# A change to a kernel

A Trainium2 kernel in raw Bass. Each change is traced through the code before it is run; then its result is given, and at the end why.

## The inputs

From the reference program:

~~~python
D_MODEL = 1024
BATCH = 1
SEQ = 128
DEPTH = 2
DEC_BATCH = 1
DEC_SEQ = 256
PAST_LEN = 128
GRID_W = 64
EPS = 1e-6
NEG_BIG = -1e30
ATTN_QBLK = 128
A_HEADS = 4
A_DIM = 32
ROPE_BASE = 10000.0
B_HEADS = 4
B_DK = 64
B_DV = 64
B_CHUNK = 32
C_HEADS = 4
C_DIM = 64
NA_WIN_H = 8
NA_WIN_W = 16
NA_QW = 16
NA_KW = NA_QW + NA_WIN_W
D_GROUPS = 4
D_GROUP_DIM = 64
A_W = A_HEADS * 2 * A_DIM
B_KW = B_HEADS * B_DK
B_VW = B_HEADS * B_DV
C_W = C_HEADS * C_DIM
D_W = D_GROUPS * D_GROUP_DIM
MIX_W = A_W + B_VW + C_W + D_W
PROJ_SPLITS = (A_W, A_W, A_W, B_KW, B_KW, B_KW, B_VW, B_VW, C_W, C_W, C_W, D_W)
PROJ_W = 3 * A_W + 3 * B_KW + 2 * B_VW + 3 * C_W + D_W
N_EXPERTS = 16
N_GROUPS = 4
TOP_K = 2
D_EXPERT = 512
kernel_name = "hybrid_dit_prefix_step"
_drawn_inputs = setup_inputs
def setup_inputs(seed: int = 0) -> dict:
    key = jax.random.key(seed)
    ks = jax.random.split(key, 26)
    f32 = jnp.float32
    nrm = lambda k, shape, s: jax.random.normal(k, shape, f32) * s
    return {
        "x_prompt": nrm(ks[0], (BATCH, SEQ, D_MODEL), 1.0),
        "x_sample": nrm(ks[1], (DEC_BATCH, DEC_SEQ, D_MODEL), 1.0),
        "cache_diff_k": nrm(ks[2], (DEC_BATCH, DEPTH, A_HEADS, PAST_LEN, 2 * A_DIM), 1.0),
        "cache_diff_v": nrm(ks[3], (DEC_BATCH, DEPTH, A_HEADS, PAST_LEN, 2 * A_DIM), 1.0),
        "cache_na_k": nrm(ks[4], (DEC_BATCH, DEPTH, C_HEADS, PAST_LEN, C_DIM), 1.0),
        "cache_na_v": nrm(ks[5], (DEC_BATCH, DEPTH, C_HEADS, PAST_LEN, C_DIM), 1.0),
        "state_hgrn": nrm(ks[6], (DEC_BATCH, DEPTH, 2, B_HEADS, B_DK, B_DV), 0.5),
        "c": nrm(ks[7], (DEC_BATCH, D_MODEL), 1.0),
        "c_ctx": nrm(ks[8], (D_MODEL,), 1.0),
        "norm1_g": 1.0 + nrm(ks[9], (DEPTH, D_MODEL), 0.05),
        "norm2_g": 1.0 + nrm(ks[10], (DEPTH, D_MODEL), 0.05),
        "ada_w": nrm(ks[11], (DEPTH, D_MODEL, 6 * D_MODEL), 0.5 * D_MODEL ** -0.5),
        "ada_b": nrm(ks[12], (DEPTH, 6 * D_MODEL), 0.02),
        "w_in": nrm(ks[13], (DEPTH, D_MODEL, PROJ_W), D_MODEL ** -0.5),
        "w_out": nrm(ks[14], (DEPTH, MIX_W, D_MODEL), MIX_W ** -0.5),
        "diff_lambda": nrm(ks[15], (DEPTH, 4, A_DIM), 0.1),
        "diff_subln_g": 1.0 + nrm(ks[16], (DEPTH, 2 * A_DIM), 0.05),
        "hgrn_lb_logits": nrm(ks[17], (DEPTH, 2, B_KW), 0.5),
        "hgrn_norm_g": 1.0 + nrm(ks[18], (DEPTH, B_DV), 0.05),
        "na_rpb": nrm(ks[19], (DEPTH, C_HEADS, 2 * NA_WIN_H - 1, 2 * NA_WIN_W - 1), 0.5),
        "router_w": nrm(ks[20], (D_MODEL, N_EXPERTS), D_MODEL ** -0.5),
        "router_b": nrm(ks[21], (N_EXPERTS,), 0.01),
        "moe_w_gate": nrm(ks[22], (DEPTH, N_EXPERTS, D_MODEL, D_EXPERT), D_MODEL ** -0.5),
        "moe_w_up": nrm(ks[23], (DEPTH, N_EXPERTS, D_MODEL, D_EXPERT), D_MODEL ** -0.5),
        "moe_w_down": nrm(ks[24], (DEPTH, N_EXPERTS, D_EXPERT, D_MODEL), D_EXPERT ** -0.5),
        "final_norm_g": 1.0 + nrm(ks[25], (D_MODEL,), 0.05),
    }
def setup_inputs(seed=0):
    import zlib
    import numpy as np
    out = dict(_drawn_inputs(seed))
    spreads = {}
    factors = {'state_hgrn': 8.0, 'hgrn_norm_g': 4.049}
    for name, (base, spread) in spreads.items():
        noise = np.random.default_rng([zlib.crc32(name.encode()), seed]).standard_normal(out[name].shape)
        drawn = base * np.exp(spread * noise) if base else spread * noise
        out[name] = __import__('jax').numpy.asarray(drawn.astype(out[name].dtype))
    for name, factor in factors.items():
        out[name] = (out[name] * factor).astype(out[name].dtype)
    return out
~~~

## The kernel

This version passes the check below. Parts that the changes do not touch are left out, as marked.

~~~python
import math
from contextlib import ExitStack
import numpy as np
import concourse.bass as bass
from concourse import mybir
F32 = mybir.dt.float32
U32 = mybir.dt.uint32
ALU = mybir.AluOpType
ACT = mybir.ActivationFunctionType
AX = mybir.AxisListType.X
P = 128
D = 1024
KC = D // P
L = 2
NT = 3
# ... lines 16 to 20 left out
NE = 16
FE = 512
FC = FE // P
BANKS = 8
# ... lines 25 to 37 left out
EXP_PER_BODY = 4
CAP = 96
SMALL = 64
FIXED = 2
CAPS = [CAP, CAP, SMALL, CAP] + [SMALL, CAP, SMALL, CAP] * 2 + [SMALL] * 4
RANKS = NE - FIXED
NLARGE = CAPS[FIXED:].count(CAP)
RANK_OF = [CAPS[FIXED:at].count(CAPS[at]) + (0 if CAPS[at] == CAP else NLARGE) for at in range(FIXED, NE)]
MAXOV = 9
QT = 32
NOWHERE = 1 << 20
# ... lines 49 to 56 stand in the diff
    if kind == "gate_rows":
        return sum(1 if c == CAP else 2 for c in CAPS[:e])
    if kind == "small":
        return sum(c == SMALL for c in CAPS[:e])
    return sum(c == CAP for c in CAPS[:e]) if kind in LARGE_ONLY else e
def use_of(kind, i, es):
    if isinstance(i, int):
        return uses_before(kind, i * EXP_PER_BODY + es)
    per_body = uses_before(kind, 2 * EXP_PER_BODY) - uses_before(kind, EXP_PER_BODY)
    return i * per_body + (uses_before(kind, EXP_PER_BODY + es) - per_body)
def cap_of(i, es):
    return CAPS[i * EXP_PER_BODY + es] if isinstance(i, int) else CAPS[EXP_PER_BODY + es]
# ... lines 69 to 81 left out
for l in range(L):
    for blk, slot in list(zip(PRE[l], MIX_SLOTS[l])) + [(("expert", l, q), expert_slot(q)) for q in range(3 * NE)]:
# ... lines 84 to 86 left out
MOD_BANK = 7
assert all(j % 4 == n % 4 for n, (_, j) in enumerate(MOD_ORDER))
assert 3 * NE % ESLOTS == 0 and 3 * EXP_PER_BODY % ESLOTS == 0
ISSUE = []
for l in range(L):
    early = [("expert", l, q) for q in range(2)]
# ... lines 93 to 95 left out
    ISSUE.append(body + [("expert", l, q) if isinstance(q, int) else q for q in late_blocks] + [("expert", l, q) for q in range(4, 3 * NE)])
# ... lines 97 to 109 left out
def group(l, j):
    return MOD_ORDER.index((l, j)) // 4
def dense_jobs(l, what):
    kind = what[0]
    if kind in ("cq", "ck", "cvdu"):
# ... lines 115 to 128 left out
def layer_jobs(l):
# ... lines 130 to 149 left out
    jobs += [("pos", l), ("cnt", l), ("lst", l)]
    return jobs
def place_jobs():
    place, n, uses = {}, 0, [0] * BANKS
    for l in range(L):
        for job in layer_jobs(l):
            b = n % MOD_BANK
            uses[b] += 1
            place[job] = (b, uses[b])
            n += 1
        if AHEAD[l]:
            b = EJOBS.index("u")
            uses[b] += 1
            place[("mod", group(*AHEAD[l][-1]))] = (b, uses[b])
        for b, kind in enumerate(EJOBS):
            place[(kind, l)] = (b, uses[b] + 1)
            uses[b] += uses_before(kind, NE) - (kind == "dn0")
# ... lines 167 to 172 stand in the diff
            place[("cm", l, n_cm // 2, n_cm % 2)] = (b, uses[b])
    return place
def hybrid_step(nc, x_prompt, x_sample, cache_diff_k, cache_diff_v, cache_na_k, cache_na_v, state_hgrn, ada_w, ada_b,
                w_in, w_out, diff_lambda, diff_subln_g, hgrn_norm_g, router_w, router_b, moe_w_gate, moe_w_up,
                moe_w_down, final_norm_g, params, rpb_pad, consts, masks, slots0, outs):
    y_prompt, y_sample, new_diff_k, new_diff_v, new_na_k, new_na_v, new_state = outs
    place = place_jobs()
    with ExitStack() as ctx:
# ... lines 181 to 184 left out
        ring = sb("ring", [P, SLOTS, BLK])
        x = sb("x", [P, NT, D])
        extra = sb("extra", [P, ESLOTS - SLOTS, BLK])
        gate = sb("gate", [P, 2, D])
        big = sb("big", [P, 7168])
        dbuf = sb("dbuf", [P, 2 * DCOLS])
        bbuf = sb("bbuf", [P, 3852])
# ... lines 192 to 203 left out
        lst = sb("lst", [P, NE, 4], U32)
# ... lines 205 to 212 left out
        def carve(buf, at, *shape):
            names = "abcde"[:len(shape)]
            v = buf[:, at:at + int(np.prod(shape))]
            if len(shape) == 1:
                return v
            return v.rearrange(f"p ({' '.join(names)}) -> p {' '.join(names)}", **dict(zip(names, shape)))
# ... lines 219 to 230 left out
        xn = carve(big, 0, NT, D)
        htok = carve(big, 0, NT, D)
        xov = carve(big, 0, D)
        ybuf = carve(big, NT * D, 2, D)
        sS = carve(big, NT * D + 2 * D, FE)
        zb = carve(big, NT * D + 2 * D + FE, FE)
        sU = carve(big, NT * D + 2 * D + 2 * FE, FE)
        def by_chunk(v):
            return v.rearrange("p (c q) -> p q c", c=FC)
        def in_rows(v):
            return v.rearrange("p (q c) -> p q c", c=FC)
        def hidden_half(t, b):
            return htok[:, t, :].rearrange("p (k q a) -> p q k a", k=KC, q=KC)[:, 4 * b:4 * b + 4]
# ... lines 244 to 250 stand in the diff
        junk = carve(big, 2 * NT * D, D)
        qT = carve(bbuf, 0, HP, T)
        kT = carve(bbuf, HP * T, 2, HP, T)
        C2 = carve(bbuf, 3 * HP * T, HP, NT, 258)
        inplace = carve(bbuf, 20 * P, 2 * NT, CAP)
        record = carve(bbuf, 20 * P + 2 * NT * CAP, 2 * NT, 3, NE)
        moved_lists = carve(bbuf, 0, RANKS, 3, RANKS)
        lists = carve(bbuf, 3 * RANKS * RANKS, 3 * NE)
        picked = carve(bbuf, 3 * RANKS * RANKS + 3 * NE, RANKS, 3)
# ... lines 260 to 270 left out
        xg = carve(dbuf, 0, 2, D)
        hTg = carve(dbuf, 2 * D, 2, KC, CAP)
        zTg = carve(dbuf, 2 * D + 2 * KC * CAP, FC, CAP)
        def rows_turned(at, cap):
            return carve(dbuf, 2 * D + at * KC * CAP, KC, cap)
        def turned_rows(p, cap):
            return p[:, 0:4 * CAP].rearrange("p (a b) -> p a b", a=4)[:, :, 0:cap]
        def products_turned(cap):
            return carve(dbuf, 2 * D + 2 * KC * CAP, FC, cap)
        last_products = carve(dbuf, 2 * D, FC, SMALL)
        mflat = mprod[:, :, :].rearrange("p a b -> p (a b)")
        rows2 = carve(dbuf, 2 * D + 2 * KC * CAP + FC * CAP, 512)
# ... lines 283 to 305 left out
        places, known = cst(P), cst(2 * NT, 2)
# ... lines 307 to 319 left out
        ss, ms, rs, nt1 = (tmp(24) for _ in range(4))
# ... lines 321 to 334 left out
        def rtr(*shape):
            v = carve(attT[:, :, :].rearrange("p a b -> p (a b)"), rtr_at[0], *shape)
            rtr_at[0] += int(np.prod(shape))
            return v
        h2T = carve(dbuf, 0, KC, T)
        logT = carve(dbuf, KC * T, T)
        diag = carve(bbuf, 0, 4, 4, P)
        scaled = carve(bbuf, 16 * P, 512)
        logit, score, selv = rtr(NT, NE), rtr(NT, NE), rtr(NT, NE)
        eqv, oh1, oh2, rest, slotc = (rtr(NT * 4, 4) for _ in range(5))
# ... lines 345 to 351 stand in the diff
        above = rtr(RANKS, RANKS)
        perm_at = rtr_at[0]
        perm = rtr(RANKS, RANKS)
        mat, mat2 = (carve(attT[:, :, :].rearrange("p a b -> p (a b)"), at, MAXOV, NE) for at in (above_at, perm_at))
        key, erank, over, order, is_late = rtr(RANKS), rtr(NE), rtr(NE), rtr(RANKS), rtr(NE)
        oeid, orow = rtr(MAXOV), rtr(MAXOV)
        m1, m2, gsc, gsel = (rtr(NT * 4) for _ in range(4))
        gm = rtr(NT)
        den = rtr(NT)
        gates = rtr(NT, NE)
        sample_row, sample_half = rtr(NE), rtr(NE)
# ... lines 363 to 371 left out
        d_yr = [[sem(f"expert_rows_landed{t}_{k}") for k in range(2)] for t in range(NT)]
        d_g = [sem(f"gathered{i}") for i in range(2)]
        d_sc = [sem(f"expert_rows_stored{i}") for i in range(2)]
# ... lines 375 to 377 left out
        s_fold, s_rows_out, s_grow = sem("late_rows_gated"), sem("expert_rows_gated"), sem("gates_of_rows_ready")
        sync_passed, pool_passed = sem("sync_passed"), sem("pool_passed")
        ov = [{k: sem(f"ov{l}_{k}") for k in ("weights_landed", "tensor", "vector", "scalar", "list_landed", "gathered", "stored",
                                        "table_cleared", "slots_scattered", "blocks_again", "slots_ready", "table_ready", "vector_step", "gate_step")} for l in range(L)]
        table = nc.dram_tensor("slot_table", (NE * T, 4), U32, kind="Internal").ap()
        hrow = nc.dram_tensor("hidden_rows", (T, D), F32, kind="Internal").ap()
        yrow = nc.dram_tensor("expert_rows", (2 * T, D), F32, kind="Internal").ap()
# ... lines 385 to 398 left out
        def bank(job, i=0):
            b, nth = place[job]
            return b, nth + i
        def begin(pe, job, i=0):
            b, nth = bank(job, i)
            if place[job][1] > 1:
                pe.wait_ge(free[b], nth - 1)
            return ps[:, b, :]
        def place_of(job):
            return ps[:, bank(job)[0], :]
        def ready(eng, job, i=0):
            b, nth = bank(job, i)
            eng.wait_ge(full[b], nth)
            return ps[:, b, :]
        def moved(eng, job, i=0):
            b, nth = bank(job, i)
            eng.wait_ge(free[b], nth)
        def release(eng, ins, job, i=0):
# ... lines 417 to 425 left out
        def block_read(sp, blk):
            if blk[0] == "ada":
                sp.wait_ge(s_rows, MOD_ORDER.index(blk[1:]) + 1)
            elif blk[0] == "expert":
                kind, e = queued(blk[2])
                if (kind, e) == ("dn1", NE - 1):
                    ready(sp, ("dnz", blk[1]))
# ... lines 433 to 446 left out
        def read_by(kind, e):
            if CAPS[e] == CAP:
                return kind
            return "dn0" if kind == "dn1" else "a"
# ... lines 451 to 455 left out
        def exponents(eng, step, l, u):
            t, hp = UNITS[u]
            c2, out = C2[:, hp, t, :], dec[u % 2]
            for n, m in enumerate(LEVELS):
# ... lines 460 to 471 left out
        def gate_of(e):
            at = slice(e, e + 1) if isinstance(e, int) else bass.ds(e, 1)
            return lst[:, at, 2].bitcast(F32)
        def stored(eng, l, i, c):
            n = 16 * ((NE - LATE) // 2 * l + c // 2)
            if isinstance(i, int):
                if n + 16 * (EXP_PER_BODY // 2) * i > 0:
                    eng.wait_ge(d_sc[c % 2], n + 16 * (EXP_PER_BODY // 2) * i)
            else:
                eng.wait_ge(d_sc[c % 2], i * (16 * (EXP_PER_BODY // 2)) + n)
        block = ctx.enter_context(nc.Block())
        @block.sync
        def _(sp):
            sp.dma_start(par[:, :], params).then_inc(d_par, 16)
            def overflow_weights(l):
# ... lines 487 to 489 left out
                with sp.If(n_ov > 0):
                    for q in range(3, ESLOTS):
                        blk = ("expert", l, q)
                        sp.wait_ge(landed[SLOT_OF[blk]], 16 * NTH[blk])
                    sp.wait_ge(o_["table_ready"], 1)
                    with sp.Fori(0, n_ov) as r:
                        e = sp.value_load(ovt[0:1, bass.ds(r + 1, 1)], min_val=0, max_val=NE - 1)
                        for q, view in enumerate((moe_w_gate, moe_w_up, moe_w_down)):
# ... lines 498 to 505 left out
            def expert_block(l, j, landed_):
# ... lines 507 to 514 left out
                sp.dma_start(slot_of(SLOT_OF["expert", l, j]).rearrange("p (k n) -> p k n", k=kc),
                             view[l].rearrange("e (p k) n -> e p k n", p=P)[e_]).then_inc(landed_, 16)
            for l in range(L):
                for i_n, blk in enumerate(ISSUE[l]):
# ... lines 519 to 527 left out
                    elif kind == "expert":
# ... lines 529 to 542 left out
                                     src.rearrange("(k p) n -> p k n", p=P)).then_inc(landed[n], 16)
                moved(sp, ("lst", l))
                sp.wait_ge(s_late, l + 1)
                for s in range(2):
                    for b in range(2):
# ... lines 548 to 554 stand in the diff
                sp.wait_ge(s_y, t + 1)
                sp.dma_start(y_sample[0, (t - 1) * P:t * P] if t else y_prompt[0], xn[:, t, :]).then_inc(d_y, 16)
            sp.wait_ge(d_y, 16 * NT)
            sp.wait_ge(d_out, 16 * 3 * L)
            sp.wait_ge(d_nk, 16 * L)
        @block.gpsimd
        def _(pool):
            n_pool = [0]
            def step(ins):
                n_pool[0] += 1
                ins.then_inc(ch_pool, 1)
                pool.wait_ge(ch_pool, n_pool[0])
# ... lines 567 to 577 left out
            for l in range(L):
                if l:
                    moved(pool, ("ao", l - 1, len(ATT) - 1))
                    block_read(pool, ("expert", l - 1, 3 * NE - 1))
                for n, src in enumerate((cache_diff_k, cache_diff_v, cache_na_k, cache_na_v)):
                    pool.dma_start(cachek[:, n, :, :], src[0, l].rearrange("h p d -> p h d")).then_inc(d_cache, 16)
                for hp in range(HP):
                    for d in range(2):
                        for h2 in range(2):
                            r = slice(64 * h2, 64 * h2 + 64)
# ... lines 588 to 597 left out
                for t in range(2):
# ... lines 599 to 601 left out
                    sn = ropes[:, t, :].unsqueeze(1).broadcast_to([P, 16, 16])
                    step(pool.tensor_tensor(rr[:, :, :, 0], pr[:, :, :, 1], sn, ALU.mult))
                    step(pool.tensor_tensor(rr[:, :, :, 1], pr[:, :, :, 0], sn, ALU.mult))
                    step(pool.tensor_tensor(v, v, ropec[:, t, :].unsqueeze(1).broadcast_to([P, 16, 32]), ALU.mult))
# ... lines 606 to 608 left out
                if l == 0:
                    for rows_, src in ((yrow[0:2 * P], x_prompt[0]), (yrow[2 * P:2 * T], x_sample[0])):
                        pool.dma_start(rows_.rearrange("(p k) d -> p k d", k=2),
                                       src.unsqueeze(1).broadcast_to([src.shape[0], 2, D])).then_inc(d_init, 16)
                    pool.dma_start(skew, rpb_pad.unsqueeze(1).broadcast_to([L * H * RPB_H, GRID_W, RPER])).then_inc(d_skew, 16)
# ... lines 614 to 632 left out
                pool.tensor_tensor(bv3, bv3, namask.unsqueeze(1).broadcast_to([P, 32, GRID_W]), ALU.add).then_inc(s_bias, 1)
# ... lines 634 to 646 left out
                for n, o_ in enumerate((oA, oB)):
# ... lines 648 to 657 left out
                    step(pool.tensor_tensor(heads, heads, rstd.unsqueeze(3).broadcast_to([P, NT, H, 64]), ALU.mult))
                    gain = gsub[:, n, l, :].unsqueeze(1).unsqueeze(1).broadcast_to([P, NT, H, 64])
# ... lines 660 to 666 left out
                def gather(e):
                    cap = CAPS[e]
                    pool.indirect_dma_start(xg[0:cap, e % 2, :], None, hrow, bass.IndirectOffsetOnAxis(lst[0:cap, e, 0:1], 0),
# ... lines 670 to 676 left out
                with pool.If(n_ov > 0):
# ... lines 678 to 686 left out
                    with pool.Fori(0, n_ov) as r:
# ... lines 688 to 694 left out
                        pool.indirect_dma_start(yrow, bass.IndirectOffsetOnAxis(lsto[0:CAP, 1:2], 0), ybuf[0:CAP, 0, :], None,
# ... lines 696 to 698 left out
                for e in range(NE + 1):
                    if e + 2 < NE:
                        ready(pool, ("xt1", l), e)
# ... lines 702 to 706 left out
                    if 0 < e <= NE - LATE:
                        cap = CAPS[e - 1]
                        if cap == CAP:
                            pool.wait_ge(s_rows_out, uses_before("dn1", NE) * l + uses_before("dn1", e))
                        else:
                            moved(pool, ("dn0", l), e - 1)
                        pool.indirect_dma_start(yrow, bass.IndirectOffsetOnAxis(lst[0:cap, e - 1, 1:2], 0), ybuf[0:cap, (e - 1) % 2, :], None,
                                                bounds_check=2 * T - 1, oob_is_err=False).then_inc(d_sc[(e - 1) % 2], 16)
                if l == L - 1:
                    pool.dma_start(fin, final_norm_g.partition_broadcast(P)).then_inc(d_fin, 16)
            pool.wait_ge(d_st, 16 * HP * 2 * L)
        @block.scalar
        def _(act):
            n_act = [0]
            def step(ins):
                n_act[0] += 1
                ins.then_inc(ch_act, 1)
                act.wait_ge(ch_act, n_act[0])
            def apart(ins):
                n_act[0] += 1
                ins.then_inc(ch_act, 1)
            def settled():
                act.wait_ge(ch_act, n_act[0])
            def squares_of(n, t):
                if n:
                    act.wait_ge(s_x, NT * (n - 1) + t + 1)
                elif t == 0:
# ... lines 734 to 736 left out
                act.activation(rs[:, t:t + 1], ss[:, t:t + 1], ACT.Sqrt, scale=1.0 / D, bias=eps).then_inc(s_ss, 1)
# ... lines 738 to 753 left out
            def modulate(l):
                act.wait_ge(s_mod, 2 * l + 1)
                for k in range(1, KC, 2):
                    job = ("hT", 2 * l, k)
                    p = ready(act, job)
                    for s, (a, b) in enumerate(((0, P), (P, T))):
# ... lines 760 to 762 left out
                        if s == 0:
                            apart(ins)
                    release(act, ins, job)
            def modulate_tile(l, t):
# ... lines 767 to 769 left out
                for n in range(4):
# ... lines 771 to 775 left out
                    if n < 3:
                        apart(ins)
# ... lines 778 to 789 left out
            for l in range(L):
# ... lines 791 to 926 left out
                def expert(i, es, first=False, last=False, next_=True):
                    e = i * EXP_PER_BODY + es
                    if not last:
                        p = ready(act, ("a", l), e)
                        if not first:
                            moved(act, *product_of(l, i, es - 1))
                        if cap_of(i, es) == CAP:
                            act.activation(by_chunk(sS)[0:CAP], in_rows(p)[0:CAP], ACT.Silu)
                            release(act, act.activation(by_chunk(sU)[2 * QT:CAP], in_rows(p)[CAP:P], ACT.Copy), ("a", l), e)
                        else:
                            act.activation(by_chunk(sS)[0:SMALL], in_rows(p)[SMALL:P], ACT.Silu).then_inc(s_silu, 1)
                    if not first and (last or next_):
                        p, cap = ready(act, ("zt", l), e - 1), cap_of(i, es - 1)
                        release(act, act.activation(last_products if last else products_turned(cap), turned_rows(p, cap), ACT.Copy), ("zt", l), e - 1)
                    if next_:
                        turned_out(e + 1, (es + 1) % 2, cap_of(i, es + 1))
                    if not last and cap_of(i, es) == CAP:
                        p = ready(act, ("u", l), use_of("u", i, es))
                        act.activation(by_chunk(sU)[0:2 * QT], in_rows(p)[2 * QT:P], ACT.Copy).then_inc(s_half, 1)
                    if not first and next_ and cap_of(i, es - 1) == CAP:
                        p = ready(act, ("dn0", l), e - 1)
                        stored(act, l, i, es - 1)
                        act.activation(ybuf[0:CAP, (es - 1) % 2, 0:512], p[0:CAP], ACT.Copy)
                        release(act, act.activation(ybuf[2 * QT:CAP, (es - 1) % 2, 512:1024], p[CAP:P], ACT.Copy), ("dn0", l), e - 1)
                    if last:
                        act.activation(rneg[:, 0, :], eps, ACT.Sqrt)
# ... lines 953 to 973 left out
        def _(dve):
            n_dve = [0]
            def step(ins):
                n_dve[0] += 1
                ins.then_inc(ch_dve, 1)
                dve.wait_ge(ch_dve, n_dve[0])
            def apart(ins):
                n_dve[0] += 1
                ins.then_inc(ch_dve, 1)
# ... lines 983 to 1025 left out
            def scales(l, which):
# ... lines 1027 to 1030 left out
                dve.tensor_tensor(a, a, g[:, l, :].unsqueeze(2).broadcast_to([P, KC, 2]), ALU.mult).then_inc(s_mod, 1)
# ... lines 1032 to 1054 left out
            def gated(l, b, t):
# ... lines 1056 to 1058 left out
                xs = x[:, t, b * 512:(b + 1) * 512]
# ... lines 1060 to 1129 left out
            for l in range(L):
# ... lines 1131 to 1293 left out
                rankb = rank.unsqueeze(1).broadcast_to([P, NT * 4, 4])
                def first_max(one_hot, values, best, n):
                    rb = rank.unsqueeze(1).broadcast_to([P, n, 4])
                    step(dve.tensor_reduce(best, values, AX, ALU.max))
                    step(dve.tensor_tensor(eqv[:, 0:n, :], values, best.unsqueeze(2).broadcast_to([P, n, 4]), ALU.is_equal))
                    step(dve.tensor_tensor(eqv[:, 0:n, :], eqv[:, 0:n, :], rb, ALU.mult))
                    step(dve.tensor_reduce(gsel[:, 0:n], eqv[:, 0:n, :], AX, ALU.max))
                    step(dve.tensor_tensor(one_hot, eqv[:, 0:n, :], gsel[:, 0:n].unsqueeze(2).broadcast_to([P, n, 4]), ALU.is_equal))
# ... lines 1302 to 1315 left out
                step(dve.tensor_tensor(gates, gates, den.unsqueeze(2).broadcast_to([P, NT, NE]), ALU.mult))
                step(dve.tensor_tensor(record[:, :, 0:2, :], strided(oh1, 0, [NE, 2 * NT], [0, 2], [1, NE]),
                                       known.unsqueeze(3).broadcast_to([P, 2 * NT, 2, NE]), ALU.mult))
                step(dve.tensor_tensor(strided(record, 2 * NE, [3 * NE * NT, 2], [3 * NE, NT], [1, NE]), both,
                                       gates.unsqueeze(1).broadcast_to([P, 2, NT, NE]), ALU.mult))
                p = ready(dve, ("pos", l))
                step(dve.tensor_tensor(tmp3, both, p[:, 0:NT * NE].rearrange("p (t e) -> p t e", t=NT)
                                       .unsqueeze(1).broadcast_to([P, 2, NT, NE]), ALU.mult))
                step(dve.tensor_reduce(place6, tmp3.rearrange("p k t e -> p (k t) e"), AX, ALU.add))
                dve.tensor_tensor(inplace, places[:, 0:CAP].unsqueeze(1).broadcast_to([P, 2 * NT, CAP]),
                                  place6.unsqueeze(2).broadcast_to([P, 2 * NT, CAP]), ALU.is_equal).then_inc(s_inpl, 1)
                release(dve, dve.tensor_tensor(posn, p[:, 0:NT * NE].rearrange("p (t e) -> p t e", t=NT),
                                       erow.unsqueeze(1).broadcast_to([P, NT, NE]), ALU.add), ("pos", l))
# ... lines 1329 to 1331 left out
                step(dve.tensor_tensor(above, key.unsqueeze(1).broadcast_to([P, RANKS, RANKS]), key.unsqueeze(2).broadcast_to([P, RANKS, RANKS]),
                                       ALU.is_gt))
                apart(dve.memset(erank[:, 0:FIXED], 0.0))
                step(dve.tensor_reduce(erank[:, FIXED:NE], above, AX, ALU.add))
                p = ready(dve, ("lst", l))
                dve.tensor_scalar(lst[0:CAP, 0:FIXED, 0], p[0:CAP, 0:FIXED], float(EMPTY), None, ALU.add).then_inc(s_lst, 1)
                release(dve, dve.tensor_copy(lists[0:CAP], p[0:CAP, 0:3 * NE]), ("lst", l))
                step(dve.tensor_scalar(over, erank, float(NLARGE), float(SMALL - CAP), ALU.is_lt, ALU.mult))
                step(dve.scalar_tensor_tensor(out=over, in0=cnt, scalar=-float(SMALL), in1=over, op0=ALU.add, op1=ALU.add))
# ... lines 1341 to 1345 left out
                step(dve.tensor_scalar(lst[0:CAP, 0:FIXED, 1], lists[0:CAP, NE:NE + FIXED], float(EMPTY), None, ALU.add))
                dve.tensor_copy(lst[0:CAP, 0:FIXED, 2].bitcast(F32), lists[0:CAP, 2 * NE:2 * NE + FIXED]).then_inc(s_lst, 1)
                def in_order():
                    step(dve.tensor_tensor(perm, rank_at.unsqueeze(2).broadcast_to([P, RANKS, RANKS]),
                                           erank[:, FIXED:NE].unsqueeze(1).broadcast_to([P, RANKS, RANKS]), ALU.is_equal))
                    step(dve.tensor_tensor(above, perm, eidx[:, FIXED:NE].unsqueeze(1).broadcast_to([P, RANKS, RANKS]), ALU.mult))
# ... lines 1352 to 1355 left out
                    step(dve.tensor_reduce(picked[0:CAP], moved_lists[0:CAP], AX, ALU.add))
                    step(dve.tensor_scalar(lst[0:CAP, FIXED:NE, 0:2], picked[0:CAP, :, 0:2], float(EMPTY), None, ALU.add))
                    dve.tensor_copy(lst[0:CAP, FIXED:NE, 2].bitcast(F32), picked[0:CAP, :, 2]).then_inc(s_perm, 1)
                    dve.wait_ge(s_perm, l + 1)
                def turned_out(e, at, cap):
                    p = ready(dve, ("xt0", l), e)
                    release(dve, dve.tensor_copy(rows_turned(at, cap)[:, 0:4, :], turned_rows(p, cap)), ("xt0", l), e)
                def rows_out(i, es):
                    e, cap, y = i * EXP_PER_BODY + es, cap_of(i, es), ybuf[:, es % 2, :]
                    g = gate_rows[0]
                    gate_rows_of(i, es, g)
                    if cap == CAP:
# ... lines 1368 to 1374 left out
                        moved(dve, ("dn0", l), e)
                        dve.tensor_tensor(y[0:CAP], y[0:CAP], g[0:CAP], ALU.mult).then_inc(s_rows_out, 1)
                        dve.wait_ge(s_rows_out, n_dn + uses_before("dn1", NE) * l + 1)
                    else:
                        p = ready(dve, ("dn0", l), e)
                        stored(dve, l, i, es)
                        dve.tensor_tensor(y[0:SMALL, 0:512], p[0:SMALL], g[0:SMALL, 0:512], ALU.mult)
                        release(dve, dve.tensor_tensor(y[0:SMALL, 512:D], p[SMALL:P], g[SMALL:P, 512:D], ALU.mult), ("dn0", l), e)
                def expert(i, es, first=False, next_=True):
                    e = i * EXP_PER_BODY + es
                    if next_:
                        turned_out(e + 1, (es + 1) % 2, cap_of(i, es + 1))
                    else:
                        p, cap = ready(dve, ("zt", l), e - 1), cap_of(i, es - 1)
                        release(dve, dve.tensor_copy(products_turned(cap), turned_rows(p, cap)), ("zt", l), e - 1)
                    if cap_of(i, es) == SMALL:
                        p = ready(dve, ("a", l), e)
                        dve.wait_ge(s_silu, use_of("small", i, es) + uses_before("small", NE) * l + 1)
                        ready(dve, ("zt", l), e - 1)
                        out, silu = (v.rearrange("p (c q) -> p c q", c=FC)[0:SMALL] for v in (zb, sS))
                        release(dve, dve.scalar_tensor_tensor(out=out, in0=silu, scalar=gate_of(e)[0:SMALL], in1=p.rearrange("p (q c) -> p c q", c=FC)[0:SMALL],
                                                              op0=ALU.mult, op1=ALU.mult), ("a", l), e)
                    else:
                        n_u = use_of("u", i, es)
                        p = ready(dve, ("u", l), n_u)
                        dve.wait_ge(s_half, n_u + uses_before("u", NE) * l + 1)
                        dve.tensor_tensor(sU.rearrange("p (c q) -> p c q", c=FC)[0:2 * QT], sU.rearrange("p (c q) -> p c q", c=FC)[0:2 * QT],
                                          p.rearrange("p (q c) -> p c q", c=FC)[0:2 * QT], ALU.add).then_inc(s_up, 1)
                        dve.wait_ge(s_up, n_u + uses_before("u", NE) * l + 1)
# ... lines 1404 to 1410 stand in the diff
                    parts = ((slice(0, CAP), slice(0, D)),) if cap == CAP else ((slice(0, SMALL), slice(0, 512)), (slice(SMALL, P), slice(512, D)))
                    for n, (r, c) in enumerate(parts):
                        rows, to = sample_row if cap == CAP else sample_half, parts[1 - n][1] if crossed else c
                        dve.scalar_tensor_tensor(out=buf[r, to], in0=gate[r, 1, c], scalar=rows[r, slice(e, e + 1) if isinstance(e, int) else bass.ds(e, 1)],
                                                 in1=gate[r, 0, c], op0=ALU.mult, op1=ALU.add).then_inc(s_grow, 1)
                    dve.wait_ge(s_grow, use_of("gate_rows", i, es) + (uses_before("gate_rows", NE) * l + len(parts)))
# ... lines 1417 to 1423 left out
                with dve.If(n_ov > 0):
# ... lines 1425 to 1432 left out
                    own(dve.tensor_tensor(tmp3, both, posn.unsqueeze(1).broadcast_to([P, 2, NT, NE]), ALU.mult))
# ... lines 1434 to 1436 left out
                    rb = ridx.unsqueeze(2).broadcast_to([P, MAXOV, NE])
                    def over_experts(v):
                        return v.unsqueeze(1).broadcast_to([P, MAXOV, NE])
# ... lines 1440 to 1455 left out
                    with dve.Fori(0, n_ov) as r:
# ... lines 1457 to 1471 left out
                        dve.scalar_tensor_tensor(out=gate_rows[0][0:CAP], in0=gate[0:CAP, 1, :], scalar=sample_row[0:CAP, 0:1],
# ... lines 1473 to 1475 left out
                        sub(dve.tensor_tensor(ybuf[0:CAP, 0, :], ps[0:CAP, 5:7, :].rearrange("p a b -> p (a b)"), gate_rows[0][0:CAP], ALU.mult), 4)
# ... lines 1477 to 1480 left out
                apart(dve.tensor_scalar(sample_row[0:CAP], lst[0:CAP, :, 0], float(P), None, ALU.is_ge))
                for r in (slice(0, SMALL), slice(SMALL, P)):
                    apart(dve.tensor_scalar(sample_half[r], lst[0:SMALL, :, 0], float(P), None, ALU.is_ge))
# ... lines 1484 to 1486 left out
                step(dve.tensor_scalar(is_late, erank, float(RANKS - LATE), None, ALU.is_ge))
                step(dve.tensor_tensor(tmp3, both, is_late.unsqueeze(1).unsqueeze(1).broadcast_to([P, 2, NT, NE]), ALU.mult))
                step(dve.tensor_reduce(kept, tmp3.rearrange("p k t e -> p (k t) e"), AX, ALU.add))
                step(dve.scalar_tensor_tensor(out=kept, in0=place6, scalar=float(CAPS[-1]), in1=kept, op0=ALU.is_lt, op1=ALU.mult))
                dve.tensor_scalar(kept, kept, -1.0, 1.0, ALU.mult, ALU.add).then_inc(s_late, 1)
                dve.wait_ge(s_late, l + 1)
                for n, (t, k) in enumerate(PE_PICKS):
# ... lines 1494 to 1504 stand in the diff
                    for e in range(EXP_PER_BODY):
                        expert(i, e)
                def added(t, k):
                    dve.wait_ge(d_yr[t][k], 16 * (l + 1))
# ... lines 1509 to 1551 stand in the diff
        @block.tensor
        def _(pe):
            def slot(l, kind, j):
                blk = (kind, l, j)
                pe.wait_ge(landed[SLOT_OF[blk]], 16 * NTH[blk])
                return ring[:, SLOT_OF[blk], :].rearrange("p (k n) -> p k n", k=KC)
            def fill(ins, job, i=0):
                ins.then_inc(full[bank(job, i)[0]], 1)
            def matmuls(out, pairs):
                for n, (a, b) in enumerate(pairs):
                    ins = pe.matmul(out, a, b, start=(n == 0), stop=(n == len(pairs) - 1))
                return ins
            def keep_running(n, b=MOD_BANK):
                for _ in range(n):
                    pe.matmul(ps[:, b, :], ident, dftl[:, 0, :], start=True, stop=True)
# ... lines 1567 to 1576 left out
            def mod_turn(q, rows=rows):
                job = ("mod", q)
                p = begin(pe, job)
# ... lines 1580 to 1582 left out
                fill(ins, job)
            def gate_spread(l, which):
                for n in range(4):
                    job = ("gbc", l, which, n // 2, n % 2)
                    p = begin(pe, job)
                    pe.wait_ge(s_diag, 8 * l + 4 * which + n + 1)
                    fill(pe.matmul(p, ones, diag[:, n, :, :].rearrange("p a b -> p (a b)"), start=True, stop=True), job)
            def transposes(job, srcs):
                p = begin(pe, job)
                for n, s in enumerate(srcs):
                    ins = pe.transpose(p[:, n * P:(n + 1) * P], s, ident)
                fill(ins, job)
# ... lines 1595 to 1599 left out
            def hidden_by_tile(n):
# ... lines 1601 to 1604 left out
                for k in range(MOD_BANK):
                    early.append(begin(pe, ("hT", n, k)))
# ... lines 1607 to 1611 left out
                for k in range(MOD_BANK):
                    fill(turned(early[k], k, 2), ("hT", n, k))
                transposes(("hT", n, KC - 1), [xn[:, t, (KC - 1) * P:KC * P] for t in range(NT)])
            def by_token(l, w, job, t, c0, c1):
                p = begin(pe, job)
                fill(matmuls(p[:, 0:c1 - c0], [(hT[:, k, t * P:(t + 1) * P], w[:, k, c0:c1]) for k in range(KC)]), job)
            def by_feature(l, w, job, c):
                p = begin(pe, job)
# ... lines 1620 to 1623 left out
                fill(ins, job)
            pe.wait_ge(s_sc, 1)
            for l in range(L):
                if l == 0:
                    for j, n in zip(ADA_FIRST, (3, 1, 2, 0)):
# ... lines 1629 to 1631 left out
                        keep_running(n, MOD_BANK - 1)
# ... lines 1633 to 1636 left out
                def dense(what):
# ... lines 1638 to 1645 left out
                    if kind == "bo":
# ... lines 1647 to 1653 left out
                        p = begin(pe, job)
# ... lines 1655 to 1895 left out
                def turn(kind, e, srcs):
                    p = begin(pe, (kind, l), e)
                    for n, s in enumerate(srcs):
                        ins = pe.transpose(p[:, n * CAP:(n + 1) * CAP], s, ident[0:CAP, 0:CAP])
                    fill(ins, (kind, l), e)
                def turn_rows(i, es):
                    pe.wait_ge(d_g[es % 2], i * (16 * EXP_PER_BODY // 2) + 16 * (NE // 2 * l + es // 2 + 1))
                    for b in range(2):
                        turn(f"xt{b}", i * EXP_PER_BODY + es, [xg[0:CAP, es % 2, k * P:(k + 1) * P] for k in range(4 * b, 4 * b + 4)])
                def quarter(p, g, a, w, start, stop):
                    return pe.matmul(p[QT * g:QT * (g + 1), :], a, w, start=start, stop=stop, tile_position=(0, QT * g))
                def expert(i, es, first=False, last=False, next_=True):
                    e = i * EXP_PER_BODY + es
                    def block(kind, back, kc):
                        if isinstance(i, int):
                            blk = ("expert", l, queue_place(kind, e - back))
                            pe.wait_ge(landed[SLOT_OF[blk]], 16 * NTH[blk])
                        else:
                            blk = ("expert", l, 3 * (EXP_PER_BODY + es) + {"a": -1, "u": 0, "dn1": 1}[kind])
                            per_body = 3 * EXP_PER_BODY // ESLOTS
                            pe.wait_ge(landed[SLOT_OF[blk]], i * (16 * per_body) + 16 * (NTH[blk] - per_body))
                        return slot_of(SLOT_OF[blk]).rearrange("p (k n) -> p k n", k=kc)
                    if not last:
# ... lines 1919 to 1924 left out
                        p = begin(pe, ("a", l), e)
# ... lines 1926 to 1930 left out
                        fill(ins, ("a", l), e)
                    def turn_products(es):
                        moved(pe, *product_of(l, i, es))
                        turn("zt", i * EXP_PER_BODY + es, [zb[0:CAP, f * P:(f + 1) * P] for f in range(FC)])
                    if not first and not last:
                        turn_products(es - 1)
                    if next_:
                        turn_rows(i, es + 1)
                    if not last and large:
                        n_u = use_of("u", i, es)
                        p = begin(pe, ("u", l), n_u)
# ... lines 1942 to 1945 left out
                        fill(ins, ("u", l), n_u)
                    if not first:
# ... lines 1948 to 1951 left out
                        job = (("dnz", l), 0) if last else (("dn0", l), e - 1)
                        p = begin(pe, *job)
                        for f in range(FC):
                            if f == FC // 2 and not last and not next_:
# ... lines 1956 to 1959 left out
                        fill(ins, *job)
                    if not first and before_large:
                        n_dn = use_of("dn1", i, es - 1)
                        p = begin(pe, ("dn1", l), n_dn)
# ... lines 1964 to 1967 left out
                        fill(ins, ("dn1", l), n_dn)
# ... lines 1969 to 1971 left out
                with pe.If(n_ov > 0):
                    for kind in EJOBS:
                        later = 1 if AHEAD[l] and kind == "u" else 0
                        if place[(kind, l)][1] - 1 - later > 0:
                            pe.wait_ge(free[place[(kind, l)][0]], place[(kind, l)][1] - 1 - later)
# ... lines 1977 to 1997 left out
                if not AHEAD[l]:
                    keep_running(4)
                turn_rows(0, 0)
                if AHEAD[l]:
                    mod_turn(group(*AHEAD[l][-1]), rows2)
                for e in range(EXP_PER_BODY):
                    expert(0, e, first=(e == 0))
# ... lines 2005 to 2030 stand in the diff
    def dft(n):
        ang = 2 * np.pi * (np.outer(np.arange(n), np.arange(n)) % n) / n
        return np.cos(ang), np.sin(ang)
    parts = [np.eye(P)]
# ... lines 2035 to 2057 left out
    parts.append(np.tile(np.arange(P, dtype=np.float64), (P, 1)))
# ... lines 2059 to 2076 left out
def kernel(**inputs):
# ... lines 2078 to 2100 left out
    shapes = {"y_prompt": (1, P, D), "y_sample": (1, 2 * P, D), "new_diff_k": (1, L, H, P, 64), "new_diff_v": (1, L, H, P, 64),
# ... lines 2102 to 2106 left out
~~~

## The check

Each version is built for the chip and then run in the instruction-level simulator with its race detector on. The run must end, and the outputs must be finite and agree with the reference within bounds. A version can fail by a data race, a semaphore race, a deadlock, NaN or inf, wrong values, a read of memory that it has not written, or a refusal by the build. The simulator fills memory that was never written with NaN and refuses most reads of bytes that still belong to an earlier tile.

## Change 1, to the kernel above

~~~diff
--- before.py
+++ after.py
@@ -49,8 +49,9 @@
 EMPTY = 1024
 EJOBS = ["xt0", "xt1", "zt", "a", "dn0", "dn1", "u"]
 NBODY = NE // EXP_PER_BODY
-LATE = 2
-PE_PICKS = [(2, 1)]
+LATE = 4
+PAIRS = LATE // 2
+PE_PICKS = [(2, 0), (2, 1)]
 assert sorted(RANK_OF) == list(range(RANKS)) and RANK_OF[-LATE:] == list(range(RANKS - LATE, RANKS))
 LARGE_ONLY = ("u", "dn1")
 def uses_before(kind, e):
@@ -167,6 +168,10 @@
         b = EJOBS.index("dn1")
         uses[b] += 1
         place[("dnz", l)] = (b, uses[b])
+        for n_cf in range(2 * NT):
+            b = EJOBS.index(("xt0", "xt1", "u")[n_cf % 3])
+            uses[b] += 1
+            place[("cf", l, n_cf // 2, n_cf % 2)] = (b, uses[b])
         for n_cm, kind in enumerate(("xt0", "xt1", "a", "u", "zt", "dn0")):
             b = EJOBS.index(kind)
             uses[b] += 1
@@ -244,7 +249,7 @@
         def by_row(v):
             return v.rearrange("p (q a k) -> p q k a", q=4, k=KC)
         yr = [carve(buf, 0, NT, D) for buf in (big, bbuf)]
-        late = carve(bbuf, NT * D, NT, P)
+        late = carve(bbuf, NT * D, PAIRS, NT, P)
         pick_diag = carve(kdT[:, :, :, :].rearrange("p a b c -> p (a b c)"), 0, len(PE_PICKS), P)
         fin = ring[:, SLOTS - 1, 0:D]
         gate_rows = [carve(bbuf, 2 * D, D), carve(big, 2 * NT * D, D)]
@@ -345,7 +350,7 @@
         both, tmp3 = strided(oh1, 0, [NT * NE, 2], [NE, NT], [1, NE]), rtr(2, NT, NE)
         slotf = rtr(NT, 2)
         place6, kept = rtr(2 * NT), rtr(2 * NT)
-        tokf = rtr(NT)
+        tokf = rtr(PAIRS, NT)
         posn, selm = rtr(NT, NE), rtr(NT, NE)
         cnt, novv, pin, pexc, ex2 = (rtr(NE) for _ in range(5))
         above_at = rtr_at[0]
@@ -548,7 +553,7 @@
                         moved(sp, ("gbc", l, 1, s, b))
                 for b in range(2):
                     sp.wait_ge(d_sc[b], 16 * ((NE - LATE) // 2) * (l + 1))
-                for t in range(NT):
+                for t in (2, 0, 1):
                     for k in range(2):
                         sp.dma_start(yr[k][:, t, :], yrow.rearrange("(t p k) d -> t k p d", t=NT, k=2)[t, k]).then_inc(d_yr[t][k], 16)
             for t in range(NT):
@@ -1404,7 +1409,7 @@
                         moved(dve, ("a", l), e)
                         release(dve, dve.scalar_tensor_tensor(out=zb[0:CAP], in0=sS[0:CAP], scalar=gate_of(e)[0:CAP], in1=sU[0:CAP],
                                                               op0=ALU.mult, op1=ALU.mult), ("u", l), n_u)
-                    if not first and next_:
+                    if not first and next_ and not (isinstance(i, int) and i * EXP_PER_BODY + es > NE - LATE):
                         rows_out(i, es - 1)
                 def gate_rows_of(i, es, buf, crossed=False):
                     e, cap = i * EXP_PER_BODY + es, cap_of(i, es)
@@ -1494,11 +1499,11 @@
                     apart(dve.tensor_scalar(pick_diag[:, n, :], ident, kept[:, NT * k + t:NT * k + t + 1], None, ALU.mult))
                 for j in range(LATE):
                     for t in range(NT):
-                        apart(dve.tensor_scalar(tokf[SMALL * j:SMALL * (j + 1), t:t + 1], lst[0:SMALL, NE - LATE + j, 0:1],
+                        apart(dve.tensor_scalar(tokf[SMALL * (j % 2):SMALL * (j % 2 + 1), j // 2, t:t + 1], lst[0:SMALL, NE - LATE + j, 0:1],
                                                 -float(P * t), None, ALU.add))
                 settled()
-                step(dve.tensor_tensor(late, places.unsqueeze(1).broadcast_to([P, NT, P]), tokf.unsqueeze(2).broadcast_to([P, NT, P]),
-                                       ALU.is_equal))
+                step(dve.tensor_tensor(late.rearrange("p j t q -> p (j t) q"), places.unsqueeze(1).broadcast_to([P, PAIRS * NT, P]),
+                                       tokf.rearrange("p j t -> p (j t)").unsqueeze(2).broadcast_to([P, PAIRS * NT, P]), ALU.is_equal))
                 for e in range(EXP_PER_BODY):
                     expert(0, e, first=(e == 0))
                 with dve.Fori(1, NBODY - 1) as i:
@@ -1509,43 +1514,55 @@
                     step(dve.scalar_tensor_tensor(out=x[:, t, :], in0=yr[k][:, t, :], scalar=kept[:, NT * k + t:NT * k + t + 1], in1=x[:, t, :],
                                                   op0=ALU.mult, op1=ALU.add))
                 def late_rows(j):
-                    job, n = (("dn0", l), NE - 2) if j == 0 else (("dnz", l), 0)
-                    p, r = ready(dve, job, n), slice(SMALL * j, SMALL * (j + 1))
-                    if j == 0:
-                        dve.wait_ge(d_sc[0], 16 * ((NE - LATE) // 2) * (l + 1))
+                    job, n = (("dn0", l), NE - LATE + j) if j < LATE - 1 else (("dnz", l), 0)
+                    pair, side = j // 2, j % 2
+                    p, r = ready(dve, job, n), slice(SMALL * side, SMALL * (side + 1))
+                    if side == 0:
+                        dve.wait_ge(d_sc[pair], 16 * ((NE - LATE) // 2) * (l + 1))
                     for b in range(2):
                         h, c = slice(SMALL * b, SMALL * (b + 1)), slice(512 * b, 512 * (b + 1))
-                        g = slice(512 * (b ^ j), 512 * (b ^ j) + 512)
-                        ins = dve.tensor_tensor(ybuf[r, 0, c], p[h], gate_rows[1][h, g], ALU.mult)
+                        g = slice(512 * (b ^ side), 512 * (b ^ side) + 512)
+                        ins = dve.tensor_tensor(ybuf[r, pair, c], p[h], gate_rows[1][h, g], ALU.mult)
                         if b == 1:
                             release(dve, ins, job, n)
-                        elif j == 0:
+                        elif side == 0:
                             apart(ins)
                         else:
                             ins.then_inc(s_fold, 1)
-                    if j == 0:
+                    if side == 0:
                         settled()
-                def completed(t):
+                def completed(t, kind="cm"):
                     for b in range(2):
-                        job, xs = ("cm", l, t, b), x[:, t, b * 512:(b + 1) * 512]
+                        job, xs = (kind, l, t, b), x[:, t, b * 512:(b + 1) * 512]
                         p = ready(dve, job)
                         release(dve, dve.tensor_tensor(xs, xs, p, ALU.add), job)
+                    if kind == "cf":
+                        return
                     dve.engine_nop().then_inc(s_x, 1)
                     dve.wait_ge(s_x, NT * (2 * l + 1) + t + 1)
-                for e in range(EXP_PER_BODY):
-                    expert(NBODY - 1, e, next_=(e < EXP_PER_BODY - 1))
+                def late_gates(j):
+                    gate_rows_of(NBODY - 1, j, gate_rows[1], crossed=(j % 2 == 1))
+                expert(NBODY - 1, 0)
+                expert(NBODY - 1, 1)
+                late_gates(0)
+                late_rows(0)
+                expert(NBODY - 1, 2)
+                late_gates(1)
+                late_rows(1)
+                for t in range(NT):
+                    completed(t, "cf")
+                expert(NBODY - 1, 3, next_=False)
                 if AHEAD[l]:
                     scales(l + 1, 0)
-                for j in range(LATE):
-                    gate_rows_of(NBODY - 1, EXP_PER_BODY - LATE + j, gate_rows[1], crossed=(j == 1))
-                late_rows(0)
+                late_gates(2)
+                late_gates(3)
+                late_rows(2)
                 added(0, 0)
                 added(0, 1)
-                late_rows(1)
+                late_rows(3)
                 added(1, 0)
                 added(1, 1)
                 completed(0)
-                added(2, 0)
                 completed(1)
                 completed(2)
                 normalize_all(2 * l + 2)
@@ -2005,26 +2022,28 @@
                 with pe.Fori(1, NBODY - 1) as i:
                     for e in range(EXP_PER_BODY):
                         expert(i, e)
+                def folded(kind, pair):
+                    pe.wait_ge(s_fold, PAIRS * l + pair + 1)
+                    for t in range(NT):
+                        picked = kind == "cm" and t in [tt for tt, _ in PE_PICKS]
+                        for b in range(2):
+                            job = (kind, l, t, b)
+                            p = place_of(job) if picked else begin(pe, job)
+                            if (t, b) == (0, 1):
+                                moved(pe, *((("dn0", l), NE - LATE + 1) if pair == 0 else (("dnz", l),)))
+                            fill(pe.matmul(p, late[:, pair, t, :], ybuf[:, pair, b * 512:(b + 1) * 512], start=not picked, stop=True), job)
                 for e in range(EXP_PER_BODY):
+                    if e == EXP_PER_BODY - 1:
+                        folded("cf", 0)
                     expert(NBODY - 1, e, next_=(e < EXP_PER_BODY - 1))
                 expert(NBODY, 0, last=True, next_=False)
-                keep_running(2)
-                pe.wait_ge(s_fold, l + 1)
-                for t in range(NT):
-                    on_pe = [(n, k) for n, (tt, k) in enumerate(PE_PICKS) if tt == t]
+                for n, (t, k) in enumerate(PE_PICKS):
+                    pe.wait_ge(d_yr[t][k], 16 * (l + 1))
                     for b in range(2):
                         job = ("cm", l, t, b)
-                        p = begin(pe, job)
-                        if (t, b) == (0, 1):
-                            moved(pe, ("dnz", l))
-                        ins = pe.matmul(p, late[:, t, :], ybuf[:, 0, b * 512:(b + 1) * 512], start=True, stop=not on_pe)
-                        if not on_pe:
-                            fill(ins, job)
-                    for n, k in on_pe:
-                        pe.wait_ge(d_yr[t][k], 16 * (l + 1))
-                        for b in range(2):
-                            job = ("cm", l, t, b)
-                            fill(pe.matmul(place_of(job), pick_diag[:, n, :], yr[k][:, t, b * 512:(b + 1) * 512], start=False, stop=True), job)
+                        p = begin(pe, job) if k == 0 else place_of(job)
+                        pe.matmul(p, pick_diag[:, n, :], yr[k][:, t, b * 512:(b + 1) * 512], start=(k == 0), stop=False)
+                folded("cm", 1)
                 if l < L - 1:
                     keep_running(4)
 def constants():
~~~

### Trace

1. The hunks, in order.
 - `LATE` 2→4, `PAIRS` = 2, and `PE_PICKS` gains (2,0).
 - `place_jobs` adds six "cf" jobs on banks xt0, xt1, u.
 - `late` grows to [PAIRS, NT, P] in `bbuf`; `tokf` grows to [PAIRS, NT].
 - Sync loads `yr` in tile order 2, 0, 1, with a smaller `d_sc` target.
 - Vector skips `rows_out` for experts 12 and up.
 - The `tokf`/`late` builders are indexed by pair.
 - `late_rows`, `completed` and `late_gates` are reordered; `added(2, 0)` goes.
 - Tensor gets `folded`, run for "cf" and "cm", with the picks first.
 - Gpsimd text is unchanged but depends on `LATE`.

2. Ranks. `CAPS` has 96 at 0, 1, 3, 5, 7, 9, 11, so `NLARGE` = 5 and experts 12..15 are small. Their `RANK_OF` is 10..13, so the assertion holds. `is_late` uses `RANKS - LATE` = 10, which matches.

3. Space. `late` is 2·3·128 = 768 words at 3072, ending at 3840 of 3852. It lies past `yr[1]` (0..3072). `inplace` (2560..3136) and `record` (3136..3424) feed the list jobs, whose result Vector took before building `late`. `tokf` grows by 3 words in `attT`; its size is left out.

4. Bank counts. cf(0,0), (0,1), (1,0), (1,1), (2,0), (2,1) fall on xt0, xt1, u, xt0, xt1, u. The second round waits in `begin` for the first round's releases, which Vector makes in the same order. xt0/xt1 of expert 15 are filled in Tensor `expert(3,2)` and released by `turned_out` in the other engines' `expert(3,2)`, before `late_rows(1)`. No cycle arises.

5. `s_fold`. `late_rows(1)` makes 2l+1 and `late_rows(3)` makes 2l+2. The latter needs dnz, which Tensor computes after it has passed the first wait. Columns 512 on are guarded by `moved` of dn0 number 13, or of dnz. Both waits name one increment.

6. Is accumulation right for tile 2? "cm" (2,b) is on zt and dn0. Pick k=0 has start=True, k=1 start=False, then `folded` uses start=False, stop=True and fills once. Each matmul covers the whole bank, so the flags do what the Trainium skill's PSUM page asks: the first write clears the bits and the rest add. `begin` on dn0 waits for expert 14's release in `late_rows(2)`, which needs no later Tensor work.

7. Gates. `late_gates(0..3)` run in expert order, so `s_grow` targets rise with `use_of("gate_rows", 3, es)`. `gate_rows[1]` is `big` 6144..7168 and overlaps `sU` (6144..6656), but experts 12..15 never use `sU`, and expert 11's read is earlier on Vector. Crossed columns match `512 * (b ^ side)`.

8. `ybuf`. Slot 0 last held expert 10 and slot 1 expert 11. `late_rows(0)` waits on `d_sc[0]` and `late_rows(2)` on `d_sc[1]`, each for 96(l+1): six stores per parity per layer. That agrees with the pool's stores of experts 0..11.

9. `yr` may land earlier now. `yr[1]` tile 2 shares bytes with `gate_rows[0]`, last read for expert 11. That product raises `s_rows_out`, pool then stores, and sync waits on `d_sc[1]`. `yr[0]` tile 2 is read by Tensor before the cm(2,b) fill, and Vector takes that fill before normalising into `xn`.

10. The reads of x: "cf" adds into x without the wait on `s_x`, but `release` waits for each add, ahead of `added(0, 0)`.

11. Which waits does the larger `LATE` remove from gpsimd? The loop is `for e in range(NE + 1)`, with stores under `0 < e <= NE - LATE`. Before, it ran to e = 14 and the last store did `moved(pool, ("dn0", l), 13)`: Vector had taken expert 13's down product, so Tensor had finished that product in `expert(3,2)`. Now the last store is at e = 12, waiting on `s_rows_out` for expert 11. The other printed wait, `ready(pool, ("xt1", l), e)`, ends at e = 13, filled by `turn_rows(3, 1)` inside Tensor `expert(3,0)`.

12. What follows on that queue? In layer 0 the next work starts with `block_read(pool, ("expert", l - 1, 3 * NE - 1))`, which waits for dnz, so it is still guarded. In layer 1 it is `pool.dma_start(fin, ...)`, with `fin = ring[:, SLOTS - 1, 0:D]`. That is a weight slot, with no wait printed in front.

13. Who reads that slot last? One block is 1024·512/128 = 4096 words, 16 KiB per partition. `ESLOTS` must divide 12; twelve slots take 192 KiB, and `big` (28 KiB) alone exceeds the remainder of about 208, so `ESLOTS` is at most 6. Assuming each of the last `ESLOTS` blocks has its own slot, the final block of every slot is number 42 or later. From the `block` formula, 3e-1 is gate e, 3e is up e and 3e+1 is down e-1. So 42 is up 14, 43 down 13, 44 gate 15, 45 up 15, 46 down 14 and 47 down 15. All are read by Tensor in `expert(3,2)` or later.

14. Old order: `moved` of dn0 13 covers blocks 42 and 43, exactly what a slot ending there needs. New order: pool can issue `fin` once Tensor has filled xt1 of 13 in `expert(3,0)` and expert 11's rows are gated. Vector gates those in `expert(3,0)` too. Nothing printed orders `fin` after Tensor's reads of the slot in `expert(3,2)`, or after sync's load of that last block. The Trainium skill's DMA page says only a completion semaphore orders transfers. `expert_slot`, `SLOTS` and lines 702 to 706 are left out; a wait there could close it.

15. Weighing. Counts, banks, folding and aliasing in the edited code close. The open place is the unedited `fin` load: it lost the dn0 wait for expert 13 and can overwrite, or race with, a weight block still due to be read. The forecast is a data race on the last ring slot in layer 1. The doubt is whether a left-out gpsimd line supplies the order.

Verdict before the run: it fails with a data race (chance of passing: 35 in 100).

### Result

The version failed with a data race.

~~~text
RaceCondition: Single-core race (core 0)
WRITE(ring) without proper synchronization with prior op WRITE(ring) that updates slot3_landed to 304, but this WRITE only waited on slot3_landed >= 288. Both are SDMA packets (numbered per (queue, engine) ring, over the whole run, in the order their producers registered them): prior is packets on HWDGE queue of SP (qSPDynamicHW) engines 0,1,2,3,4,5,6,7,8,9,10,11,12,13,14,15 (#137 on engine 0); current is packets on SWDGE queue 0 (qPoolDynamic) engines 0,1,2,3,4,5,6,7,8,9,10,11,12,13,14,15 (#139 on engine 0): different DMA queues, and nothing but a waited semaphore orders packets across queues [cut]
Prior Instruction I-826 :  SP DMACopy wait:S[bank3_filled]>=89 out=[dt.float32@ring_set+12288:[[16384, 128], [1, 4096]], R64[SP_bcreg0_lo:SP_bcreg0_hi]] in=[dt.float32@moe_w_up_set:R[SP_tmp_822][[4096, 128], [1, 4096]], R64[SP_bcreg0_lo:SP_bcreg0_hi]] queue=qSPDynamicHW mode=Copy oob_is_err=True cce_op=AluOpType.bypass single_packet=False ant_dge_precooked=True  update:S[slot3_landed]+=16
Current Instruction I-1781 :  PL DMACopy out=[dt.float32@ring_set+12288:[[16384, 128], [1, 1024]]] in=[dt.float32@final_norm_g_set:[[0, 128], [1, 1024]]] queue=qPoolDynamic mode=Copy oob_is_err=True cce_op=AluOpType.bypass single_packet=False ant_dge_precooked=False  update:S[final_gain_landed]+=16
~~~

## Trying a fix

Step 14 found it: I-826 is the `moe_w_up` load on SP raising `slot3_landed` to 304; I-1781, the `fin` load, had only 288 behind it. The message's tail is cut. `ready` of `("dnz", l)` supplies the order, since Tensor fills it after its last weight read.

~~~diff
--- before.py
+++ after.py
@@ -719,4 +719,5 @@
                                                 bounds_check=2 * T - 1, oob_is_err=False).then_inc(d_sc[(e - 1) % 2], 16)
                 if l == L - 1:
+                    ready(pool, ("dnz", l))
                     pool.dma_start(fin, final_norm_g.partition_broadcast(P)).then_inc(d_fin, 16)
             pool.wait_ge(d_st, 16 * HP * 2 * L)
~~~

Tensor waits for each weight block before reading it, and `dnz` follows all those reads, so both the landing and the reads precede `fin`. No cycle shows: Pool has already issued every store and gather by then, and `dnz` needs nothing later from Pool. No later job in layer 1 fills that bank, so the count stays exact. The remaining risk is a second fault hidden by this one, in `folded` or the earlier `yr` order. Chance of passing: 83 in 100.

The patched version passed the check.

The patch cures the fault in the simulator; the patched version was not run on a chip. The wait on `("dnz", l)` reaches past the last up block to the down product of expert 15, so it gives up any overlap of `fin` with those last products. `moved(pool, ("dn0", l), NE - 3)`, the wait that the store loop's last trip made before the change, is another candidate, untried. The pass does not tell which block filled slot 3 last.

## Why change 1 failed

Only a waited completion semaphore orders DMAs on different queues, by the message and the Trainium skill's DMA page. Before the change, the last trip of Pool's store loop ran `moved(pool, ("dn0", l), e - 1)` for expert 13. Tensor fills that job after the "a" job of expert 14, which waits for up weights 14. With `LATE = 4` the loop's last store is expert 11's, and neither its wait on `s_rows_out` nor any other wait of Pool covers that load. Without such a wait a chip could mix final gains and expert weights; not run.

The trace in hindsight. The forecast was right, and steps 11, 12 and 14 decided it. Step 13 rested on the left-out `expert_slot`, assuming each of the last blocks has its own slot. The message confirms slot 3, whose partition step of 16384 words makes four ring slots of 4096, and an up-weight load as the earlier write. Block 42, up 14, likely fits best, since the old wait covered it and not up 15. Step 14's doubt about lines 702 to 706 is settled: no wait there covered 304. Step 14 also feared Tensor's reads; the message names only the two writes. The patched version passed, so no second fault showed in `folded` or the earlier `yr` order.

To carry over. When a constant shortens a loop on one queue, check what the queue issues after the loop, especially a DMA into a reused buffer: the dropped last trips may have held its only wait.
